# A change to a kernel

A Trainium2 kernel in Tile for eight cores. Each change is traced through the code before it is run; then its result is given, and at the end why.

## The inputs

From the reference program:

~~~python
D_MODEL = 1024
BATCH = 1
SEQ = 512
DEPTH = 2
MEM_LEN = 256
GRID_W = 64
CHUNK = 128
Q_BLOCK = 128
EPS = 1e-6
GM_GROUPS = 4
GM_GROUP_DIM = 128
GM_WIDTH = GM_GROUPS * GM_GROUP_DIM
HEAD_DIM = 64
N_Q_HEADS = 8
N_KV_HEADS = 2
Q_PER_KV = N_Q_HEADS // N_KV_HEADS
ATT_WIDTH = N_Q_HEADS * HEAD_DIM
KV_WIDTH = N_KV_HEADS * HEAD_DIM
ROPE_THETA = 10000.0
MIX_WIDTH = GM_WIDTH + ATT_WIDTH
IN_WIDTH = 2 * GM_WIDTH + ATT_WIDTH + 2 * KV_WIDTH
SPLITS = (GM_WIDTH, 2 * GM_WIDTH, 2 * GM_WIDTH + ATT_WIDTH, 2 * GM_WIDTH + ATT_WIDTH + KV_WIDTH)
X_HEADS = 4
X_HEAD_DIM = D_MODEL // X_HEADS
N_EXPERTS = 16
EC_FACTOR = 2
EXPERT_FF = 1024
kernel_name = 'hybrid_gmlp_gqa_ec_encoder'
_drawn_inputs = setup_float32
def setup_float32(seed: int = 0) -> dict:
    key = jax.random.key(0)
    ks = jax.random.split(key, 24)
    def nrm(k, shape, scale):
        return jax.random.normal(k, shape, jnp.float32) * scale
    def gain(k, shape):
        return 1.0 + 0.05 * jax.random.normal(k, shape, jnp.float32)
    L, D = DEPTH, D_MODEL
    return {
        'x': nrm(ks[0], (BATCH, SEQ, D), 1.0),
        'mem': nrm(ks[1], (BATCH, MEM_LEN, D), 1.0),
        'mix_norm_g': gain(ks[2], (L, D)),
        'w_in': nrm(ks[3], (L, D, IN_WIDTH), D ** -0.5),
        'gm_v_norm_g': gain(ks[4], (L, GM_WIDTH)),
        'gm_w_s': nrm(ks[5], (L, GM_GROUPS, CHUNK, CHUNK), CHUNK ** -0.5),
        'gm_b_s': gain(ks[6], (L, GM_GROUPS, CHUNK)),
        'q_norm_g': gain(ks[7], (L, HEAD_DIM)),
        'k_norm_g': gain(ks[8], (L, HEAD_DIM)),
        'branch_norm_g': gain(ks[9], (L, 2, GM_WIDTH)),
        'w_out': nrm(ks[10], (L, MIX_WIDTH, D), MIX_WIDTH ** -0.5),
        'xattn_norm_g': gain(ks[11], (L, D)),
        'mem_norm_g': gain(ks[12], (D,)),
        'xattn_w_q': nrm(ks[13], (L, D, D), D ** -0.5),
        'xattn_w_kv': nrm(ks[14], (L, D, 2 * D), D ** -0.5),
        'xattn_w_o': nrm(ks[15], (L, D, D), D ** -0.5),
        'ffn_norm_g': gain(ks[16], (L, D)),
        'w_router': nrm(ks[17], (L, D, N_EXPERTS), D ** -0.5),
        'w_gate': nrm(ks[18], (L, N_EXPERTS, D, EXPERT_FF), D ** -0.5),
        'w_up': nrm(ks[19], (L, N_EXPERTS, D, EXPERT_FF), D ** -0.5),
        'w_down': nrm(ks[20], (L, N_EXPERTS, EXPERT_FF, D), EXPERT_FF ** -0.5),
        'final_norm_g': gain(ks[21], (D,)),
    }
def setup_float32(seed=0):
    import zlib
    import numpy as np
    out = dict(_drawn_inputs(seed))
    spreads = {}
    factors = {'xattn_norm_g': 5.971, 'mem_norm_g': 5.861, 'ffn_norm_g': 2.703}
    for name, (base, spread) in spreads.items():
        noise = np.random.default_rng([zlib.crc32(name.encode()), seed]).standard_normal(out[name].shape)
        drawn = base * np.exp(spread * noise) if base else spread * noise
        out[name] = jnp.asarray(drawn.astype(out[name].dtype))
    for name, factor in factors.items():
        out[name] = (out[name] * factor).astype(out[name].dtype)
    return out
def setup_inputs():
    return {k: jnp.asarray(v).astype(jnp.bfloat16) for k, v in setup_float32(0).items()}
~~~

## The kernel

This version passes the check below. Parts that the changes do not touch are left out, as marked.

~~~python
import math
import numpy as np
import concourse.bass as bass
import concourse.tile as tile
from concourse import mybir
D = mybir.dt
F32, F16, BF, F32R = D.float32, D.float16, D.bfloat16, D.float32r
I32 = D.int32
A = mybir.ActivationFunctionType
O = mybir.AluOpType
AX = mybir.AxisListType
G = [list(range(8))]
EPS = 1e-6
P = 128
EXP_SET = "natural_log_exp_and_others"
def input_shard_spec():
    c = ("core_a", "core_b", "hbm")
    return {
        "x": (None, c, None),
        "gm_w_s": (None, None, "hbm", None),
        "gm_b_s": (None, None, "hbm"),
        "w_gate": (None, c, None, None),
        "w_up": (None, c, None, None),
        "w_down": (None, c, None, None),
    }
def _tables():
# ... lines 27 to 31 left out
    C = np.repeat(cs, 2, axis=1).T
    S = np.repeat(sn, 2, axis=1).T.copy()
    S[0::2] *= -1
    rope = np.concatenate([np.tile(C, (2, 1)), np.tile(S, (2, 1))], 1).astype(np.float32)
# ... lines 36 to 39 left out
    i2 = np.tile(np.eye(64, dtype=np.float32), (2, 1))
    u = np.tile(np.triu(np.ones((64, 64), np.float32), 1), (2, 1))
    it = np.tile(np.arange(64, dtype=np.float32), 2)[:, None]
    cst = np.concatenate([ident, perm, blk, i2, u, it], 1).astype(np.float32)
    return rope, cst
def kernel(tc, ins, outs):
# ... lines 46 to 49 left out
    V, S, T, Q = nc.vector, nc.scalar, nc.tensor, nc.sync
    st = {"set": None, "pre": None, "since": []}
    def nosync(frm, to):
        tc.add_manual_dep(frm.ins, to.ins.name, mybir.DependencyInfo(mybir.DependencyClass.NoSync, mybir.DependencyReason.DATA), reason="act table order")
    def use_set(name):
        if st["set"] == name:
            return
        p = S.preload_act_table_set(name)
        for i in st["since"]:
            nosync(p, i)
        if st["pre"] is not None:
            nosync(p, st["pre"])
        st.update(set=name, pre=p, since=[])
    def act(out, in_, func, **kw):
        need = {A.Ln: EXP_SET, A.Exp: EXP_SET, A.Gelu_apprx_tanh: "gelu_apprx_tanh_and_others", A.Silu: "silu_and_others"}.get(func)
        if need:
            use_set(need)
        i = S.activation(out, in_, func, **kw)
        if need:
            nosync(i, st["pre"])
            st["since"].append(i)
        return i
    def mm(out, lhsT, rhs, start, stop, skip=False, **kw):
        return T.matmul(out, lhsT, rhs, start=start, stop=stop, skip_group_check=skip, **kw)
# ... lines 74 to 79 left out
    ):
        pid = nc.partition_id()
        def ps(shape, dtype=F32):
            return pp.tile(shape, dtype, tag="ps", name="ps")
        def wk(shape, dtype, tag, bufs=1):
            return kp.tile(shape, dtype, tag=tag, name=tag, bufs=bufs)
# ... lines 86 to 88 left out
        cst = cp.tile([P, 513], F32, name="cst")
        rope = cp.tile([P, 2, 64], F32, name="rope")
        rope_src = rope_d[:, :].rearrange("p (a t) -> p a t", a=2)
        gls = [cp.tile([64, 128], BF, name=f"gl{i}") for i in range(3)]
        rows, nrow = {}, [0, 0, 0]
        def gload(name, i, n, eng, parts):
            rows[name] = (i, nrow[i])
            for lo, hi, c0, c1, src, v in parts:
                o = gls[i][nrow[i] + lo : nrow[i] + hi, c0:c1]
                eng.dma_start(out=o if v is None else o.rearrange(v[0], **v[1]), in_=src)
            nrow[i] += n
        def rowsof(ap):
            return ap.rearrange("l (c p) -> (l c) p", p=128)
        gload("mix", 0, 16, S, [(0, 16, 0, 128, rowsof(ins["mix_norm_g"][:, :]), None)])
        S.dma_start(out=cst[:], in_=cst_d[:, :])
        for nm, key in (("qn", "q_norm_g"), ("kn", "k_norm_g")):
            src = ins[key][:, :].unsqueeze(1).broadcast_to([2, 2, 64])
            gload(nm, 1, 2, S, [(0, 2, 0, 128, src, ("l (s p) -> l s p", {"s": 2}))])
        gp = nc.gpsimd
        gp.dma_start(out=rope[:], in_=rope_src[:, :, bass.ds(pid * 64, 64)])
        gload("mem", 1, 8, gp, [(0, 8, 0, 128, ins["mem_norm_g"][:].rearrange("(c p) -> c p", p=128), None)])
        gload("gv", 1, 8, gp, [(0, 8, 0, 128, rowsof(ins["gm_v_norm_g"][:, :]), None)])
        bn = ins["branch_norm_g"]
        gload("bg", 1, 8, gp, [(4 * l, 4 * l + 4, 0, 128, bn[l, 0, :].rearrange("(c p) -> c p", p=128), None) for l in range(2)])
        gload("ba", 1, 8, gp, [(4 * l, 4 * l + 4, 0, 128, bn[l, 1, :].rearrange("(s c p) -> c s p", s=2, p=64), ("c (s p) -> c s p", {"s": 2})) for l in range(2)])
        gload("xat", 2, 16, gp, [(0, 16, 0, 128, rowsof(ins["xattn_norm_g"][:, :]), None)])
        gload("ffn", 2, 16, gp, [(0, 16, 0, 128, rowsof(ins["ffn_norm_g"][:, :]), None)])
        gload("fin", 2, 8, gp, [(0, 8, 0, 128, ins["final_norm_g"][:].rearrange("(c p) -> c p", p=128), None)])
        NB = 5
        DEPTH = 4
        sent = []
        def wload(out, in_):
            i = Q.dma_start(out=out, in_=in_)
            if len(sent) >= DEPTH:
                tc.add_manual_dep(i.ins, sent[-DEPTH].ins.name, mybir.DependencyInfo(mybir.DependencyClass.Sync, mybir.DependencyReason.DATA), reason="bound the weight queue")
            sent.append(i)
        W, todo = {}, []
        def grab(src, n=1024):
            t = wp.tile([P, 8, 1024], BF, tag="w", name="w", bufs=NB)
            for k in range(8):
                wload(t[:, k, 0:n], src[:, k, :])
            return t
        def kp_(v):
            return v.rearrange("(k p) n -> p k n", p=128)
        def load_out(l):
            t = wp.tile([P, 8, 1024], BF, tag="w", name="w", bufs=NB)
            src = ins["w_out"][l]
            for k in range(4):
                wload(t[:, k, :], kp_(src)[:, k, :])
            v = src[512:1024, :].rearrange("(s c p) n -> s p c n", s=2, p=64)
            for s in range(2):
                for c in range(2):
                    wload(t[s * 64 : s * 64 + 64, 4 + 2 * c : 6 + 2 * c, :], v[s][:, 2 * c : 2 * c + 2, :])
            return t
        def load_kv(l):
            t = wp.tile([P, 8, 256], BF, tag="wkv", name="wkv", bufs=2)
            v = ins["xattn_w_kv"][l].rearrange("(k p) (s n) -> p k s n", p=128, s=2)
            for s in range(2):
                wload(t[:, :, s * 128 : s * 128 + 128], v[:, :, s, bass.ds(pid * 128, 128)])
            return t
        for l in range(2):
            todo += [
                (("qkv", l), lambda l=l: grab(kp_(ins["w_in"][l])[:, :, 1024:1792], n=768)),
                (("uv", l), lambda l=l: grab(kp_(ins["w_in"][l])[:, :, 0:1024])),
                (("out", l), lambda l=l: load_out(l)),
                (("q", l), lambda l=l: grab(kp_(ins["xattn_w_q"][l]))),
                (("o", l), lambda l=l: grab(kp_(ins["xattn_w_o"][l]))),
            ]
            for nm, e in (("w_gate", 0), ("w_up", 0), ("w_gate", 1), ("w_up", 1), ("w_down", 0), ("w_down", 1)):
                todo.append(((nm, e, l), lambda nm=nm, e=e, l=l: grab(kp_(ins[nm][l, e]))))
        def more(n=1):
            for _ in range(n):
                if todo:
                    key, f = todo.pop(0)
                    W[key] = f()
        more(2)
        mem_in = xp.tile([P, 2, 1024], BF, tag="x2", name="mem_in")
        wload(mem_in[:], ins["mem"][0].rearrange("(c p) f -> p c f", p=128))
        wkvs = [load_kv(0)]
        more(1)
        wkvs.append(load_kv(1))
        ws = wk([64, 8, 128], BF, "vp")
        gp.dma_start(out=ws[:], in_=ins["gm_w_s"][:, :, :, :].rearrange("l g i j -> i (l g) j"))
        bs = cp.tile([P, 8, 64], BF, name="bs")
        gp.dma_start(out=bs[:], in_=ins["gm_b_s"][:, :, :].rearrange("l g i -> (l g i)").unsqueeze(0).broadcast_to([P, 512]))
        wr = cp.tile([P, 16, 16], BF, name="wr")
        gp.dma_start(out=wr[:], in_=ins["w_router"][:, :, :].rearrange("l (k p) e -> p (l k) e", p=128))
        more(2)
        id32, blk32 = cst[:, 0:128], cst[:, 256:384]
        i2, upper, iota = cst[:, 384:448], cst[:, 448:512], cst[:, 512:513]
        def const(dtype, src, m, a, name, n=P):
            t = cp.tile([P, n], dtype, name=name)
            V.tensor_scalar(t[:], src[:, 0:n], m, a, op0=O.mult, op1=O.add)
            return t
        idbf = const(BF, id32, 1.0, 0.0, "idbf")
        o1024 = const(F32R, id32, 0.0, 1.0 / 1024, "o1024")
        o512 = const(F32R, id32, 0.0, 1.0 / 512, "o512")
        b64r = const(F32R, blk32, 1.0 / 64, 0.0, "b64r")
        eps = cp.tile([P, 1], F32, name="eps")
        V.memset(eps[:], EPS)
        xT = cp.tile([P, 8, 64], F32, name="xT")
        xps = ps([P, 8, 64], BF)
        for c in range(8):
            T.transpose(xps[:, c, :], x_in[:, c * 128 : c * 128 + 128], idbf[0:64, 0:64])
        V.tensor_copy(xT[:], xps[:])
        gT = [cp.tile([P, 64], F32, name=f"gT{i}") for i in range(3)]
        def gains(i):
            n = nrow[i]
            gps = ps([P, 64], BF)
            T.transpose(gps[:, 0:n], gls[i][0:n, :], idbf[0:n, 0:n])
            V.tensor_copy(gT[i][:, 0:n], gps[:, 0:n])
        gains(0)
        def gain(name, l, n):
            i, a = rows[name]
            return gT[i][:, a + l * n : a + l * n + n]
        def consts2():
            r = {}
            r["id16"] = const(F16, id32, 1.0, 0.0, "id16")
            r["blkb"] = const(BF, blk32, 1.0, 0.0, "blkb")
            r["halfb"] = const(BF, blk32, 0.5, 0.0, "halfb")
            r["upi"] = cp.tile([P, 64], I32, name="upi")
            V.tensor_copy(r["upi"][:], upper)
            r["ccon"] = cp.tile([P, 512], BF, name="ccon")
            for c in range(8):
                V.memset(r["ccon"][:, c * 64 : c * 64 + 64], c * 0.5)
            r["b1024"] = const(BF, id32, 0.0, 1.0 / 1024, "b1024")
            r["b512"] = const(BF, id32, 0.0, 1.0 / 512, "b512")
# ... lines 216 to 219 left out
            for i in range(8):
                T.transpose(wps[:, i, :], ws[:, i, :], idbf[0:64, 0:64])
            r["wst"] = cp.tile([P, 8, 64], BF, name="wst")
            V.tensor_copy(r["wst"][:], wps[:])
            return r
        km, vm = {}, {}
        ac = [xp.tile([P, 8], F32, name=f"ac{l}") for l in range(2)]
        def exchange(stream, *parts):
            outs_ = [p[0] for p in parts]
            with tc.collective(replica_groups=G, shared_outs=outs_, sems=len(parts), stream=stream) as cc:
                incs = [cc.remote_dma_broadcast_einops(dst, src, remote_sem=s_, **kw) for s_, (dst, src, kw) in zip(cc.sems, parts)]
                for s_, inc, dst in zip(cc.sems, incs, outs_):
                    cc.wait_inc(s_, inc, acquire=[dst])
        def rstd_of(pst, n, tag):
            ln = wk([P, n], F32, tag + "ln")
            act(ln[:], pst, A.Ln, bias=eps[:])
            rs = wk([P, n], F32, tag)
            act(rs[:], ln[:], A.Exp, scale=-0.5)
            return rs
        def col_stats(src, nch, ones):
            sq = wk([P, nch, 64], ones.dtype, "sq")
            S.activation(sq[:], src, A.Square)
            pst = ps([P, 64])
            for c in range(nch):
                mm(pst[:], ones[:], sq[:, c, :], c == 0, c == nch - 1)
            return pst
        def bc(ap, n):
            return ap.unsqueeze(1).broadcast_to([ap.shape[0], n, ap.shape[-1]])
        def gb(g, n=64):
            return g.unsqueeze(2).broadcast_to([g.shape[0], g.shape[1], n])
        def scaled(src, g, nch, ns, tag):
            if ns == 1:
                h = wk([P, nch, 64], F16, tag + "h")
                for a in range(0, nch, 4):
                    V.tensor_tensor(h[:, a : a + 4, :], src[:, a : a + 4, :], gb(g[:, a : a + 4]), op=O.mult)
                return [h]
            xg = wk([P, nch, 64], F32, "xg")
            hi = wk([P, nch, 64], F16, tag + "h")
            lo = wk([P, nch, 64], F16, tag + "l")
            for a in range(0, nch, 4):
                z = slice(a, a + 4)
                V.tensor_tensor(xg[:, z, :], src[:, z, :], gb(g[:, z]), op=O.mult)
                V.tensor_copy(hi[:, z, :], xg[:, z, :])
            for a in range(0, nch, 4):
                z = slice(a, a + 4)
                V.tensor_tensor(lo[:, z, :], xg[:, z, :], hi[:, z, :], op=O.subtract)
            return [hi, lo]
        def split2(src, shape, tag):
            hi, lo = wk(shape, F16, tag), wk(shape, F16, tag + "l")
            V.tensor_copy(hi[:], src)
            V.tensor_tensor(lo[:], src, hi[:], op=O.subtract)
            return [hi, lo]
        def proj(out, lhs, hs, nk=8):
            n = nk * len(hs)
            i = 0
            for h in hs:
                for k in range(nk):
                    mm(out, lhs(k), h[:, k, :], i == 0, i == n - 1)
                    i += 1
        def proj_bank(out, nm, lhs, hs, ks, off=0):
            n = len(hs) * nm * len(ks)
            i = 0
            for h in hs:
                for m in range(nm):
                    for k in ks:
                        mm(out[:, m, :], lhs(m, k), h[:, k - off, :], i == 0, i == n - 1, True)
                        i += 1
        def memory_norm():
            ss = wk([P, 2], F32, "mss")
            for c in range(2):
                junk = wk([P, 1024], F16, "sq")
                S.activation(junk[:], mem_in[:, c, :], A.Square, scale=1.0 / 32, accum_out=ss[:, c : c + 1])
            mcol = rstd_of(ss[:], 2, "mcol")
            mh = xp.tile([P, 2, 8, 256], F16, tag="x3", name="mh")
            g = gain("mem", 0, 8)
            for b in range(2):
                pt = ps([P, 4, 2, 128], BF)
# ... lines 297 to 299 left out
                        T.transpose(pt[:, f, c, :], mem_in[:, c, fc * 128 : fc * 128 + 128], idbf[:])
                ptv = pt[:].rearrange("p f c n -> p f (c n)")
                for f in range(4):
                    fc = b * 4 + f
                    S.activation(mh[:, 0, fc, :], ptv[:, f, :], A.Copy, scale=g[:, fc : fc + 1])
                    V.scalar_tensor_tensor(mh[:, 1, fc, :], ptv[:, f, :], g[:, fc : fc + 1], mh[:, 0, fc, :], op0=O.mult, op1=O.subtract)
            dm = wk([P, 2, 128], F32, "rz")
            for c in range(2):
                V.tensor_scalar(dm[:, c, :], id32, mcol[:, c : c + 1], None, op0=O.mult)
            return mh, dm, mcol
        def memory_row(mem):
            mh, dm, mcol = mem
            pb = ps([P, 256])
            mm(pb[:], C["one128"][:], dm[:].rearrange("p c t -> p (c t)"), True, True)
            mrs = cp.tile([P, 256], F32, name="mrs")
            S.copy(mrs[:], pb[:])
            return mh, mrs, mcol
        def memory_kv(l, wkv, mem):
            mh, mrs, mcol = mem
            nh = 2 if l == 0 else 1
            km[l] = [xp.tile([P, 8, 256], F16, tag=f"km{i}", name="km") for i in range(nh)]
            vm[l] = [xp.tile([P, 8, 2, 128], F16, tag=f"vm{i}", name="vm") for i in range(nh)]
# ... lines 322 to 342 left out
        def layer(l, mid):
            ns = 2 if l == 0 else 1
            AT = F32 if l == 0 else F16
# ... lines 346 to 359 left out
            def qk_norm(pq, n, g, tag):
# ... lines 361 to 371 left out
                act(ms[:], ms[:], A.Exp, scale=-0.5)
                t1 = wk([P, n, 64], F32, tag + "t1")
                V.tensor_tensor(t1[:], qg[:], bc(rope[:, 0, :], n), op=O.mult)
                t2 = wk([P, n, 64], F32, tag + "t2")
                V.tensor_tensor(t2[:], psw[:], bc(rope[:, 1, :], n), op=O.mult)
                V.tensor_tensor(t1[:], t1[:], t2[:], op=O.add)
                return t1, ms
            if l == 0:
                proj(pk[:, 0, :], lambda k: wA[:, k, 512:640], hs)
                proj(pvv[:], lambda k: wA[:, k, 640:768], hs)
                gains(1)
            t1, ms = qk_norm(pk[:], 1, gain("kn", l, 1), "k")
            vvs = wk([P, 64], AT, "vvs")
            V.tensor_tensor(vvs[:], pvv[:], rs[:], op=O.mult)
            kvs = wk([P, ns, 64], F16, "kvs")
            vva = xp.tile([P, 512], AT, tag="vva", name="vva")
            kva = [xp.tile([P, 512], F16, tag=f"kva{i}", name="kva") for i in range(ns)]
            if ns == 1:
                V.tensor_tensor(kvs[:], t1[:], ms[:], op=O.mult)
            else:
                V.tensor_tensor(t1[:], t1[:], ms[:], op=O.mult)
                V.tensor_copy(kvs[:, 0:1, :], t1[:])
                V.tensor_tensor(kvs[:, 1:2, :], t1[:], kvs[:, 0:1, :], op=O.subtract)
            gat = {"repeat": "R p f -> S p (R f)"}
            exchange("kv", (vva[:], vvs[:], gat), *[(kva[i][:], kvs[:, i, :], gat) for i in range(ns)])
            qf = []
            def do_q():
                pq = ps([P, 4, 64])
                for i in range(8 * ns):
                    for c in range(4):
                        for s in range(2):
                            k, a = i % 8, s * 256 + c * 64
                            mm(pq[s * 64 : s * 64 + 64, c, :], wA[:, k, a : a + 64], hs[i // 8][:, k, :], i == 0 and c == 0, i == 8 * ns - 1 and c == 3, True)
                t1, ms = qk_norm(pq[:], 4, gain("qn", l, 1), "q")
                qf.extend(wk([P, 4, 64], F16, f"qf{i}") for i in range(ns))
                if ns == 1:
                    V.tensor_tensor(qf[0][:], t1[:], ms[:], op=O.mult)
                else:
                    V.tensor_tensor(t1[:], t1[:], ms[:], op=O.mult)
                    V.tensor_copy(qf[0][:], t1[:])
                    V.tensor_tensor(qf[1][:], t1[:], qf[0][:], op=O.subtract)
            def do_uv():
                pgv = ps([P, 4, 64])
                proj_bank(pgv, 4, lambda m, k: wB[:, k, 512 + m * 128 : 640 + m * 128], hs, range(8))
                pgu = ps([P, 4, 64])
                proj_bank(pgu, 4, lambda m, k: wB[:, k, m * 128 : m * 128 + 128], hs, range(8))
                gv = wk([P, 4, 64], F32, "gv")
                V.tensor_tensor(gv[:], pgv[:], bc(rs[:], 4), op=O.mult)
                gu = wk([P, 4, 64], F32, "gu")
                V.tensor_tensor(gu[:], pgu[:], bc(rs[:], 4), op=O.mult)
                act(gv[:], gv[:], A.Gelu_apprx_tanh)
                act(gu[:], gu[:], A.Gelu_apprx_tanh)
                if l == 0:
                    C.update(consts2())
                    gains(2)
                pgs = col_stats(gv[:], 4, on512)
                rv = rstd_of(pgs[:], 64, "rsv")
                vn = wk([P, 4, 64], AT, "vn")
                V.tensor_tensor(vn[:], gv[:], bc(rv[:], 4), op=O.mult)
                va = xp.tile([P, 8, 256], AT, tag="x1", name="va")
                exchange("va", (va[:], vn[:].rearrange("p g t -> p (g t)"), {"repeat": "R p f -> S p R f"}))
                return va, gu
            if l == 0:
                do_q()
                va, gu = do_uv()
            else:
                va, gu = do_uv()
                do_q()
            more(2)
            mid(0)
            ka = kva
            idA = id32 if l == 0 else C["id16"][:]
            pvt = ps([P, 4, 128], AT)
            for j in range(4):
                T.transpose(pvt[:, j, :], vva[:, j * 128 : j * 128 + 128], idA)
            vo = [wk([P, 4, 128], AT, f"vo{kv}") for kv in range(2)]
            for kv in range(2):
                a, b = kv * 64, 64 - kv * 64
                V.tensor_scalar(vo[kv][:, :, b : b + 64], bc(id32[:, 0:64], 4), 0.0, 1.0, op0=O.mult, op1=O.add)
                V.tensor_copy(vo[kv][:, :, a : a + 64], pvt[:, :, a : a + 64])
            mx = wk([P, 4], BF, "mx")
            dg = wk([P, 4, 128], BF, "dg")
            pt = [wk([P, 4, 256], AT, f"pt{kv}") for kv in range(2)]
            for i in range(2):
                for kv in range(2):
                    h0 = kv * 64
                    sp = ps([P, 512])
                    mm(sp[:], qf[0][h0 : h0 + 64, 2 * i : 2 * i + 2, :], ka[0][h0 : h0 + 64, :], True, True)
                    ix = kv * 2 + i
                    V.tensor_reduce(mx[:, ix : ix + 1], sp[:], axis=AX.X, op=O.max)
                    V.tensor_scalar(dg[:, ix, :], idbf[:], mx[:, ix : ix + 1], None, op0=O.mult)
            for jp in range(2):
                for kv in range(2):
                    h0 = kv * 64
                    sT = ps([P, 2, 256])
                    for jj in range(2):
                        j = jp * 2 + jj
                        for n, (ki, qi) in enumerate(((0, 0), (0, 1), (1, 0))[: 2 * ns - 1]):
                            mm(sT[:, jj, :], ka[ki][h0 : h0 + 64, j * 128 : j * 128 + 128], qf[qi][h0 : h0 + 64, :, :], jj == 0 and n == 0, False, True)
                    for jj in range(2):
                        for i in range(2):
                            mm(sT[:, jj, i * 128 : i * 128 + 128], C["negb"][:], dg[:, kv * 2 + i, :], False, jj == 1 and i == 1, True)
                    act(pt[kv][:, jp * 2 : jp * 2 + 2, :], sT[:], A.Exp, scale=0.125)
            mid(1)
            vp = wk([P, 4, 2, 64], AT, "vp")
            V.tensor_copy(vp[:].rearrange("p g r t -> p r g t"), va[:, bass.ds((pid // 2) * 2, 2), :].rearrange("p r (g t) -> p r g t", g=4))
            pv2 = ps([P, 4, 128], AT)
            for g in range(4):
                T.transpose(pv2[:, g, :], vp[:, g, :, :], idA)
            vs = [wk([P, 4, 128], F16, f"vtk{i}") for i in range(ns)]
            V.tensor_copy(vs[0][:], pv2[:])
# ... lines 483 to 485 left out
            for g in range(4):
                for i, v in enumerate(vs):
                    mm(pmx[:, g, :], v[:, g, :], C["wst"][:, l * 4 + g, :], i == 0, i == ns - 1)
            gm = wk([P, 4, 64], F32, "gm")
            V.tensor_tensor(gm[:], pmx[:], gb(gain("gv", l, 4)), op=O.mult)
            V.tensor_tensor(gm[:], gm[:], bs[:, l * 4 : l * 4 + 4, :], op=O.add)
            V.tensor_tensor(gm[:], gm[:], gu[:], op=O.mult)
            po = [ps([P, 256]) for _ in range(2)]
            for kv in range(2):
                for j in range(4):
                    mm(po[kv][:], vo[kv][:, j, :], pt[kv][:, j, :], j == 0, j == 3)
            rz = wk([P, 256], F32, "rz")
            for kv in range(2):
                a, b = kv * 64, 64 - kv * 64
                act(rz[a : a + 64, :], po[kv][b : b + 64, :], A.Ln)
            act(rz[:], rz[:], A.Exp, scale=-1.0)
            at = wk([P, 4, 64], F32, "at")
            for kv in range(2):
                a = kv * 64
                V.tensor_tensor(at[a : a + 64].rearrange("p c t -> p (c t)"), po[kv][a : a + 64, :], rz[a : a + 64, :], op=O.mult)
            def branch(src, g, k0, tag):
                pb = col_stats(src[:], 4, on512)
                hb = scaled(src, g, 4, ns, "mg" + tag)
                rb = rstd_of(pb[:], 64, "rb" + tag)
                pw = ps([P, 8, 64])
                proj_bank(pw, 8, lambda m, k: W["out", l][:, k, m * 128 : m * 128 + 128], hb, range(k0, k0 + 4), off=k0)
                u = wk([P, 8, 64], F32, "xg")
                V.tensor_tensor(u[:], pw[:], bc(rb[:], 8), op=O.mult)
                V.tensor_tensor(xT[:], xT[:], u[:], op=O.add)
            branch(gm, gain("bg", l, 4), 0, "g")
            branch(at, gain("ba", l, 4), 4, "a")
            more()
            hs = scaled(xT, gain("xat", l, 8), 8, ns, "h")
            pq2 = ps([P, 8, 64])
            if l == 0:
                pst = col_stats(xT[:], 8, on1024)
            proj_bank(pq2, 8, lambda m, k: W["q", l][:, k, m * 128 : m * 128 + 128], hs, range(8))
            if l == 1:
                pst = col_stats(xT[:], 8, on1024)
            rs = rstd_of(pst[:], 64, "rsx")
            more()
            if ns == 1:
                q2 = [wk([P, 8, 64], F16, "q2")]
                V.tensor_tensor(q2[0][:], pq2[:], bc(rs[:], 8), op=O.mult)
            else:
                q32 = wk([P, 8, 64], F32, "xg")
                V.tensor_tensor(q32[:], pq2[:], bc(rs[:], 8), op=O.mult)
                q2 = split2(q32[:], [P, 8, 64], "q2")
            psx = ps([P, 2, 256])
# ... lines 535 to 568 left out
            for vi, pi in prods:
                for h in range(4):
                    for dh in range(2):
                        for kc in range(2):
                            n += 1
                            mm(po2[:, h, dh, :], vm[l][vi][:, 2 * h + dh, kc, :], px[pi][:, kc, h * 64 : h * 64 + 64], n == 1, n == 16 * len(prods), True)
            rz2 = wk([P, 4, 64], F32, "rz")
            act(rz2[:], psm[:].rearrange("p (h t) -> p h t", h=4), A.Ln)
            act(rz2[:], rz2[:], A.Exp, scale=-1.0)
            rzb = rz2[:].unsqueeze(2).broadcast_to([P, 4, 2, 64])
            if l == 0:
                o32 = wk([P, 4, 2, 64], F32, "xg")
                V.tensor_tensor(o32[:], po2[:], rzb, op=O.mult)
                oxv = split2(o32[:].rearrange("p h d t -> p (h d) t"), [P, 8, 64], "ox")
            else:
                ox = wk([P, 4, 2, 64], F16, "ox")
                V.tensor_tensor(ox[:], po2[:], rzb, op=O.mult)
                oxv = [ox[:].rearrange("p h d t -> p (h d) t")]
            pwo = ps([P, 8, 64])
            proj_bank(pwo, 8, lambda m, k: W["o", l][:, k, m * 128 : m * 128 + 128], oxv, range(8))
            V.tensor_tensor(xT[:], xT[:], pwo[:], op=O.add)
            more()
            def token_stats(lo):
                pcol = ps([P, 2])
                if lo:
                    sqb = wk([P, 8, 64], BF, "sq")
                    S.activation(sqb[:], xT[:], A.Square)
                    for k in range(8):
                        for o in range(2):
                            mm(pcol[o * 64 : o * 64 + 64, :], sqb[:, k, :], C["b1024"][:, 0:2], k == 0, k == 7)
                else:
                    sqd = wk([P, 8, 128], F32R, "pt1")
                    S.activation(sqd[:, :, 0:64], xT[:], A.Square)
                    gp.tensor_tensor(sqd[:, :, 64:128], xT[:], xT[:], op=O.mult)
                    for k in range(8):
                        mm(pcol[:], sqd[:, k, :], o1024[:, 0:2], k == 0, k == 7)
                return rstd_of(pcol[:, 0:1], 1, "rst")
            def token_major(h, dtype, rcol, idt, tag, after=(), pdt=F16):
                pht = [ps([64, 512], pdt) for _ in range(2)]
                for c in range(8):
                    T.transpose(pht[c // 4][:, c % 4 * 128 : c % 4 * 128 + 128], h[:, c, :], idt)
                ht = [wk([64, 512], dtype, tag + str(n)) for n in range(2)]
                i = [
                    V.tensor_scalar(ht[0][:], pht[0][:], rcol[0:64, :], None, op0=O.mult),
                    S.activation(ht[1][:], pht[1][:], A.Copy, scale=rcol[0:64, :]),
                ]
                for a, b in zip(i, after):
                    nosync(a, b)
                return ht
            TS["stats"], TS["major"] = token_stats, token_major
            hs = scaled(xT, gain("ffn", l, 8), 8, 2, "h")
            plg = ps([P, 16])
            def logits(i):
                for k in range(8):
                    for o in range(2):
                        mm(plg[o * 64 : o * 64 + 64, :], hs[i][:, k, :], wr[:, l * 8 + k, :], k == 0 and i == 0, k == 7 and i == 1)
            logits(0)
            rcol = token_stats(l == 1)
            logits(1)
            nmx = wk([P, 1], F32, "nmx")
            V.tensor_reduce(nmx[:], plg[:], axis=AX.X, op=O.max, negate=True)
            V.tensor_tensor(nmx[:], nmx[:], rcol[:], op=O.mult)
            ex = wk([P, 16], F32, "ex")
            sm = wk([P, 1], F32, "sm")
            a_ex = act(ex[:], plg[:], A.Exp, scale=rcol[:], bias=nmx[:], accum_out=sm[:])
            V.reciprocal(sm[:], sm[:])
            af = wk([P, 8], F32, f"af{l}")
            ev = ex[:].rearrange("p (s e) -> p e s", e=2)
            for o in range(2):
                V.tensor_scalar(af[o * 64 : o * 64 + 64, :], ev[o * 64 : o * 64 + 64, o, :], sm[o * 64 : o * 64 + 64, :], None, op0=O.mult)
            a_af = V.tensor_scalar(af[:].bitcast(I32), af[:].bitcast(I32), -2, None, op0=O.bitwise_and)
            exchange("ac", (ac[l][:], af[:], {"rearrange": "R p S -> S p R"}))
            ht = token_major(hs[0], F16, rcol, C["id16"][:], "ht", (a_af, a_ex))
            ha = xp.tile([P, 2, 4, 512], F16, tag="x2", name="ha")
            exchange("ha", *[(ha[:, n], ht[n][:], {"repeat": "R (j p) f -> S (R p) j f", "sizes": {"j": 4, "p": 16}}) for n in range(2)])
            mid(2)
            acl = ac[l]
            da = wk([P, 8, 64], F32, "qg")
            V.tensor_tensor(da[:], bc(i2, 8), gb(acl[:]), op=O.mult)
            par = ps([P, 512])
            mm(par[:], blk32, da[:].rearrange("p r t -> p (r t)"), True, True)
            ar = wk([P, 512], F32, "qt1")
            S.copy(ar[:], par[:])
            up = wk([P, 8], F32, "up")
            V.tensor_scalar(up[:].bitcast(I32), acl[:].bitcast(I32), 1, None, op0=O.bitwise_or)
            thr = wk([P, 8, 64], F32, "qt2")
            V.tensor_tensor(thr[:].bitcast(I32), gb(acl[:]).bitcast(I32), bc(C["upi"][:], 8), op=O.bitwise_or)
            prk = ps([P, 512])
            mm(prk[:], C["blkb"][:], C["ccon"][:], True, False, True)
            gd = wk([P, 512], BF, "gd")
            V.tensor_tensor(gd[:], ar[:], thr[:].rearrange("p r t -> p (r t)"), op=O.is_lt)
            mm(prk[:], C["blkb"][:], gd[:], False, False, True)
            for n in range(7):
                R = 7 - n
# ... lines 663 to 665 left out
                R = n
# ... lines 667 to 694 left out
            for e in range(2):
                wg, wu = W["w_gate", e, l], W["w_up", e, l]
                xe = [xs[:, :, e * 64 : e * 64 + 64]]
                pg = ps([P, 8, 64])
                proj_bank(pg, 8, lambda m, k: wg[:, k, m * 128 : m * 128 + 128], xe, range(8))
                act(sl[:], pg[:], A.Silu)
                for b in range(2):
                    pu = ps([P, 4, 64])
                    proj_bank(pu, 4, lambda m, k: wu[:, k, (4 * b + m) * 128 : (4 * b + m) * 128 + 128], xe, range(8))
                    V.tensor_tensor(z[:, 4 * b : 4 * b + 4, e * 64 : e * 64 + 64], sl[:, 4 * b : 4 * b + 4, :], pu[:], op=O.mult)
                more(2)
            pa = xp.tile([P, 8, 512], F16, tag="x1", name="pa")
            pt_ = xp.tile([P, 8, 8, 64], F16, tag="x3", name="pt_")
            pav = pa[:].rearrange("p s f -> p (s f)")
            ptv = pt_[:].rearrange("p s c t -> p (s c t)")
            pieces = []
            ya = wk([P, 4, 256], F16, "pt0")
            for c0, c1 in ((0, 4), (4, 6), (6, 8)):
                nch = c1 - c0
                src = ptv[:, c0 * 512 : c1 * 512]
                dst = pav[:, c0 * 512 : c1 * 512].rearrange("p (s f) -> p s f", s=8)
                pieces.append((dst, src, {"rearrange": "R p (S f) -> S p R f"}, c0, nch))
                sv = src.rearrange("p (s c t) -> p s c t", s=8, c=nch)
                for b in range(c0 // 2, c1 // 2):
                    py = ps([P, 256])
                    for k in range(8):
                        for e in range(2):
                            mm(py[e * 64 : e * 64 + 64, :], z[:, k, e * 64 : e * 64 + 64], W["w_down", e, l][:, k, b * 256 : b * 256 + 256], k == 0, k == 7)
                    y = ya[:, b, :]
                    if b % 2 == 0:
                        V.tensor_scalar(y, py[:], gate[:], None, op0=O.mult)
                    else:
                        S.activation(y, py[:], A.Copy, scale=gate[:])
                    for i in range(2):
                        c = 2 * b + i
                        pc = ps([P, 512])
                        mm(pc[:], y[:, i * 128 : i * 128 + 128], dt4, True, True)
                        (V.tensor_copy if i == 0 else S.copy)(sv[:, :, c - c0, :], pc[:].rearrange("p (s t) -> p s t", s=8))
            more(2)
            exchange("pa", *[p[:3] for p in pieces])
            for dst, src, kw, c0, nch in pieces:
                psum = ps([P, nch, 64])
                for R in range(8):
                    mm(psum[:], C["id16"][:], dst[:, R, :], R == 0, R == 7)
                V.tensor_tensor(xT[:, c0 : c0 + nch, :], xT[:, c0 : c0 + nch, :], psum[:], op=O.add)
        C, TS, M = {}, {}, {}
        def mid0(i):
            if i == 0:
                M["m"] = memory_norm()
            if i == 1:
                M["m"] = memory_row(M["m"])
                memory_kv(0, wkvs[0], M["m"])
            if i == 2:
                memory_kv(1, wkvs[1], M["m"])
# ... lines 749 to 756 left out
        oa = wp.tile([64, 2, 8, 512], BF, tag="w", name="w", bufs=NB)
# ... lines 758 to 761 left out
~~~

## The check

Each version is built for the chip and then run in the instruction-level simulator with its race detector on. The run must end, and the outputs must be finite and agree with the reference within bounds. A version can fail by a data race, a semaphore race, a deadlock, NaN or inf, wrong values, a read of memory that it has not written, or a refusal by the build. The simulator fills memory that was never written with NaN and refuses most reads of bytes that still belong to an earlier tile. Tile gives a tile its slot at its first write; tiles of one tag take their slots in the order in which the code first writes them, while other ready work may be reordered; a deadlock over slots is found when the kernel is built.

## Change 1, to the kernel above

~~~diff
--- before.py
+++ after.py
@@ -117,8 +117,11 @@
         NB = 5
         DEPTH = 4
         sent = []
+        hold = []
         def wload(out, in_):
             i = Q.dma_start(out=out, in_=in_)
+            while hold:
+                tc.add_manual_dep(i.ins, hold.pop().ins.name, mybir.DependencyInfo(mybir.DependencyClass.Sync, mybir.DependencyReason.DATA), reason="let the exchange go first")
             if len(sent) >= DEPTH:
                 tc.add_manual_dep(i.ins, sent[-DEPTH].ins.name, mybir.DependencyInfo(mybir.DependencyClass.Sync, mybir.DependencyReason.DATA), reason="bound the weight queue")
             sent.append(i)
@@ -127,6 +130,11 @@
             t = wp.tile([P, 8, 1024], BF, tag="w", name="w", bufs=NB)
             for k in range(8):
                 wload(t[:, k, 0:n], src[:, k, :])
+            return t
+        def grab_cols(src):
+            t = wp.tile([P, 8, 1024], BF, tag="w", name="w", bufs=NB)
+            for b in range(4):
+                wload(t[:, :, b * 256 : b * 256 + 256], src[:, :, b * 256 : b * 256 + 256])
             return t
         def kp_(v):
             return v.rearrange("(k p) n -> p k n", p=128)
@@ -155,24 +163,27 @@
                 (("o", l), lambda l=l: grab(kp_(ins["xattn_w_o"][l]))),
             ]
             for nm, e in (("w_gate", 0), ("w_up", 0), ("w_gate", 1), ("w_up", 1), ("w_down", 0), ("w_down", 1)):
-                todo.append(((nm, e, l), lambda nm=nm, e=e, l=l: grab(kp_(ins[nm][l, e]))))
-        def more(n=1):
+                todo.append(((nm, e, l), lambda nm=nm, e=e, l=l: (grab_cols if nm == "w_down" else grab)(kp_(ins[nm][l, e]))))
+        def more(n=1, after=None):
+            if after is not None and todo:
+                hold.append(after)
             for _ in range(n):
                 if todo:
                     key, f = todo.pop(0)
                     W[key] = f()
-        more(2)
+        more(1)
         mem_in = xp.tile([P, 2, 1024], BF, tag="x2", name="mem_in")
         wload(mem_in[:], ins["mem"][0].rearrange("(c p) f -> p c f", p=128))
+        more(1)
+        ws = wk([64, 8, 128], BF, "vp")
+        wload(ws[:], ins["gm_w_s"][:, :, :, :].rearrange("l g i j -> i (l g) j"))
+        bs = cp.tile([P, 8, 64], BF, name="bs")
+        wload(bs[:], ins["gm_b_s"][:, :, :].rearrange("l g i -> (l g i)").unsqueeze(0).broadcast_to([P, 512]))
         wkvs = [load_kv(0)]
         more(1)
+        wr = cp.tile([P, 16, 16], BF, name="wr")
+        wload(wr[:], ins["w_router"][:, :, :].rearrange("l (k p) e -> p (l k) e", p=128))
         wkvs.append(load_kv(1))
-        ws = wk([64, 8, 128], BF, "vp")
-        gp.dma_start(out=ws[:], in_=ins["gm_w_s"][:, :, :, :].rearrange("l g i j -> i (l g) j"))
-        bs = cp.tile([P, 8, 64], BF, name="bs")
-        gp.dma_start(out=bs[:], in_=ins["gm_b_s"][:, :, :].rearrange("l g i -> (l g i)").unsqueeze(0).broadcast_to([P, 512]))
-        wr = cp.tile([P, 16, 16], BF, name="wr")
-        gp.dma_start(out=wr[:], in_=ins["w_router"][:, :, :].rearrange("l (k p) e -> p (l k) e", p=128))
         more(2)
         id32, blk32 = cst[:, 0:128], cst[:, 256:384]
         i2, upper, iota = cst[:, 384:448], cst[:, 448:512], cst[:, 512:513]
@@ -206,6 +217,9 @@
             r["id16"] = const(F16, id32, 1.0, 0.0, "id16")
             r["blkb"] = const(BF, blk32, 1.0, 0.0, "blkb")
             r["halfb"] = const(BF, blk32, 0.5, 0.0, "halfb")
+            r["fold"] = cp.tile([P, 128], F32, name="fold")
+            for o in range(2):
+                V.tensor_copy(r["fold"][:, o * 64 : o * 64 + 64], i2)
             r["upi"] = cp.tile([P, 64], I32, name="upi")
             V.tensor_copy(r["upi"][:], upper)
             r["ccon"] = cp.tile([P, 512], BF, name="ccon")
@@ -387,13 +401,17 @@
             vva = xp.tile([P, 512], AT, tag="vva", name="vva")
             kva = [xp.tile([P, 512], F16, tag=f"kva{i}", name="kva") for i in range(ns)]
             if ns == 1:
-                V.tensor_tensor(kvs[:], t1[:], ms[:], op=O.mult)
+                kv_last = V.tensor_tensor(kvs[:], t1[:], ms[:], op=O.mult)
             else:
                 V.tensor_tensor(t1[:], t1[:], ms[:], op=O.mult)
                 V.tensor_copy(kvs[:, 0:1, :], t1[:])
                 V.tensor_tensor(kvs[:, 1:2, :], t1[:], kvs[:, 0:1, :], op=O.subtract)
             gat = {"repeat": "R p f -> S p (R f)"}
             exchange("kv", (vva[:], vvs[:], gat), *[(kva[i][:], kvs[:, i, :], gat) for i in range(ns)])
+            if l == 0:
+                mid(0)
+            else:
+                more(2, after=kv_last)
             qf = []
             def do_q():
                 pq = ps([P, 4, 64])
@@ -438,7 +456,6 @@
                 va, gu = do_uv()
                 do_q()
             more(2)
-            mid(0)
             ka = kva
             idA = id32 if l == 0 else C["id16"][:]
             pvt = ps([P, 4, 128], AT)
@@ -472,7 +489,6 @@
                         for i in range(2):
                             mm(sT[:, jj, i * 128 : i * 128 + 128], C["negb"][:], dg[:, kv * 2 + i, :], False, jj == 1 and i == 1, True)
                     act(pt[kv][:, jp * 2 : jp * 2 + 2, :], sT[:], A.Exp, scale=0.125)
-            mid(1)
             vp = wk([P, 4, 2, 64], AT, "vp")
             V.tensor_copy(vp[:].rearrange("p g r t -> p r g t"), va[:, bass.ds((pid // 2) * 2, 2), :].rearrange("p r (g t) -> p r g t", g=4))
             pv2 = ps([P, 4, 128], AT)
@@ -509,11 +525,19 @@
                 rb = rstd_of(pb[:], 64, "rb" + tag)
                 pw = ps([P, 8, 64])
                 proj_bank(pw, 8, lambda m, k: W["out", l][:, k, m * 128 : m * 128 + 128], hb, range(k0, k0 + 4), off=k0)
-                u = wk([P, 8, 64], F32, "xg")
-                V.tensor_tensor(u[:], pw[:], bc(rb[:], 8), op=O.mult)
-                V.tensor_tensor(xT[:], xT[:], u[:], op=O.add)
-            branch(gm, gain("bg", l, 4), 0, "g")
-            branch(at, gain("ba", l, 4), 4, "a")
+                return pw, rb
+            def residual(pw, rb):
+                for a in range(0, 8, 4):
+                    z4 = slice(a, a + 4)
+                    u = wk([P, 4, 64], F32, "gm" if a else "rz")
+                    V.tensor_tensor(u[:], pw[:, z4, :], bc(rb[:], 4), op=O.mult)
+                    V.tensor_tensor(xT[:, z4, :], xT[:, z4, :], u[:], op=O.add)
+            bg_ = branch(gm, gain("bg", l, 4), 0, "g")
+            ba_ = branch(at, gain("ba", l, 4), 4, "a")
+            if l == 0:
+                mid(1)
+            residual(*bg_)
+            residual(*ba_)
             more()
             hs = scaled(xT, gain("xat", l, 8), 8, ns, "h")
             pq2 = ps([P, 8, 64])
@@ -587,7 +611,6 @@
             pwo = ps([P, 8, 64])
             proj_bank(pwo, 8, lambda m, k: W["o", l][:, k, m * 128 : m * 128 + 128], oxv, range(8))
             V.tensor_tensor(xT[:], xT[:], pwo[:], op=O.add)
-            more()
             def token_stats(lo):
                 pcol = ps([P, 2])
                 if lo:
@@ -597,11 +620,14 @@
                         for o in range(2):
                             mm(pcol[o * 64 : o * 64 + 64, :], sqb[:, k, :], C["b1024"][:, 0:2], k == 0, k == 7)
                 else:
-                    sqd = wk([P, 8, 128], F32R, "pt1")
-                    S.activation(sqd[:, :, 0:64], xT[:], A.Square)
-                    gp.tensor_tensor(sqd[:, :, 64:128], xT[:], xT[:], op=O.mult)
-                    for k in range(8):
-                        mm(pcol[:], sqd[:, k, :], o1024[:, 0:2], k == 0, k == 7)
+                    sqf = wk([P, 8, 64], F32R, "sq")
+                    S.activation(sqf[:], xT[:], A.Square)
+                    pp2 = ps([P, 2])
+                    for k in range(4):
+                        mm(pp2[:], sqf[:, 2 * k : 2 * k + 2, :], o1024[:, 0:2], k == 0, k == 3)
+                    half = wk([P, 2], F32, "half")
+                    V.tensor_copy(half[:], pp2[:])
+                    mm(pcol[:], C["fold"][:], half[:], True, True)
                 return rstd_of(pcol[:, 0:1], 1, "rst")
             def token_major(h, dtype, rcol, idt, tag, after=(), pdt=F16):
                 pht = [ps([64, 512], pdt) for _ in range(2)]
@@ -637,6 +663,7 @@
             for o in range(2):
                 V.tensor_scalar(af[o * 64 : o * 64 + 64, :], ev[o * 64 : o * 64 + 64, o, :], sm[o * 64 : o * 64 + 64, :], None, op0=O.mult)
             a_af = V.tensor_scalar(af[:].bitcast(I32), af[:].bitcast(I32), -2, None, op0=O.bitwise_and)
+            more(1, after=a_af)
             exchange("ac", (ac[l][:], af[:], {"rearrange": "R p S -> S p R"}))
             ht = token_major(hs[0], F16, rcol, C["id16"][:], "ht", (a_af, a_ex))
             ha = xp.tile([P, 2, 4, 512], F16, tag="x2", name="ha")
@@ -707,30 +734,33 @@
             pt_ = xp.tile([P, 8, 8, 64], F16, tag="x3", name="pt_")
             pav = pa[:].rearrange("p s f -> p (s f)")
             ptv = pt_[:].rearrange("p s c t -> p (s c t)")
-            pieces = []
             ya = wk([P, 4, 256], F16, "pt0")
+            pieces, home = [], {}
             for c0, c1 in ((0, 4), (4, 6), (6, 8)):
-                nch = c1 - c0
                 src = ptv[:, c0 * 512 : c1 * 512]
                 dst = pav[:, c0 * 512 : c1 * 512].rearrange("p (s f) -> p s f", s=8)
-                pieces.append((dst, src, {"rearrange": "R p (S f) -> S p R f"}, c0, nch))
-                sv = src.rearrange("p (s c t) -> p s c t", s=8, c=nch)
-                for b in range(c0 // 2, c1 // 2):
-                    py = ps([P, 256])
-                    for k in range(8):
-                        for e in range(2):
-                            mm(py[e * 64 : e * 64 + 64, :], z[:, k, e * 64 : e * 64 + 64], W["w_down", e, l][:, k, b * 256 : b * 256 + 256], k == 0, k == 7)
-                    y = ya[:, b, :]
-                    if b % 2 == 0:
-                        V.tensor_scalar(y, py[:], gate[:], None, op0=O.mult)
-                    else:
-                        S.activation(y, py[:], A.Copy, scale=gate[:])
-                    for i in range(2):
-                        c = 2 * b + i
-                        pc = ps([P, 512])
-                        mm(pc[:], y[:, i * 128 : i * 128 + 128], dt4, True, True)
-                        (V.tensor_copy if i == 0 else S.copy)(sv[:, :, c - c0, :], pc[:].rearrange("p (s t) -> p s t", s=8))
-            more(2)
+                pieces.append((dst, src, {"rearrange": "R p (S f) -> S p R f"}, c0, c1 - c0))
+                for c in range(c0, c1):
+                    home[c] = src.rearrange("p (s c t) -> p s c t", s=8, c=c1 - c0)[:, :, c - c0, :]
+            def down(b):
+                py = ps([P, 256])
+                for k in range(8):
+                    for e in range(2):
+                        mm(py[e * 64 : e * 64 + 64, :], z[:, k, e * 64 : e * 64 + 64], W["w_down", e, l][:, k, b * 256 : b * 256 + 256], k == 0, k == 7)
+                if b % 2 == 0:
+                    V.tensor_scalar(ya[:, b, :], py[:], gate[:], None, op0=O.mult)
+                else:
+                    S.activation(ya[:, b, :], py[:], A.Copy, scale=gate[:])
+            def combine(b):
+                for i in range(2):
+                    pc = ps([P, 512])
+                    mm(pc[:], ya[:, b, i * 128 : i * 128 + 128], dt4, True, True)
+                    (V.tensor_copy if i == 0 else S.copy)(home[2 * b + i], pc[:].rearrange("p (s t) -> p s t", s=8))
+            down(0)
+            for b in range(1, 4):
+                down(b)
+                combine(b - 1)
+            combine(3)
             exchange("pa", *[p[:3] for p in pieces])
             for dst, src, kw, c0, nch in pieces:
                 psum = ps([P, nch, 64])
~~~

### Trace

1. The hunks, in order.
 - `hold` and `wload`: an optional extra Sync edge on the next weight load.
 - `grab_cols`: the `w_down` tile filled by four column loads instead of eight row loads; tag "w", NB=5.
 - `more(n, after)`, with the start order regrouped; `ws` (tag "vp"), `bs` and `wr` move from the gpsimd queue to `wload`.
 - `fold`, a new [128,128] F32 constant.
 - `kv_last`; `mid(0)` moves up to just after the "kv" exchange for layer 0; layer 1 gets `more(2, after=kv_last)`.
 - Both old calls `mid(0)` and `mid(1)` go; for l == 0, `mid(1)` now follows both `branch` calls.
 - `branch` returns `pw, rb`; `residual` adds in halves through tags "rz" and "gm".
 - `more()` after `pwo` goes; `more(1, after=a_af)` comes before the "ac" exchange.
 - `token_stats(False)`: tag "sq", PSUM `pp2`, new tag "half".
 - `down`/`combine` replace the nested loop; `more(2)` before "pa" goes.

2. Do the weight tiles still arrive in time? The list is qkv, uv, out, q, o, then wg0, wu0, wg1, wu1, wd0, wd1 for each layer. The start takes 1+1+1+2 = 5 tiles, filling NB=5. In layer 0, `more(2)` gives wg0 and wu0, two single calls give wg1 and wu1, `more(1, after=a_af)` gives wd0, and the expert loop gives wd1, qkv1, then uv1, out1. At the start of layer 1, `more(2, after=kv_last)` gives q1 and o1, before `W["q", l]` and `W["o", l]` are read. In effect wg0 replaces qkv0, wd1 replaces wg0, q1 replaces wd0. The replaced tile's readers come earlier in the code each time, so this closes.

3. Can the `hold` edge hang? In layer 1 `hold` takes `kv_last`, defined exactly where ns == 1, and the first load of q1 pops it. `a_af` needs the router, whose weights precede wd0. Nothing that `a_af` or `kv_last` needs is loaded behind the held load. The argument order `i.ins, ….ins.name` matches that of the `sent[-DEPTH]` edge. Closed.

4. Are `ws`, `bs` and `wr` written before use? `ws` is read in `consts2` and `bs` in the `gm` add, both later and under the same names. `ws` is the first tile of tag "vp", and the later `vp` comes after its last read. Closed.

5. Is `memory_norm` early enough for its gains? It reads `gain("mem", 0, 8)`, a row of `gls[1]`; `gains(1)` runs in the `if l == 0` block before `exchange("kv", ...)`. `mem_in` was loaded at the start. Its writes include `dm = wk([P, 2, 128], F32, "rz")`, and `wk` has bufs=1, so `dm` holds the only "rz" slot until its last reader has run.

6. Who reads `dm`, and when? `memory_norm` returns it as part of `M["m"]`. The reader is `memory_row`: `mm(pb[:], C["one128"][:], dm[:]...)`, reached by `mid0` at `i == 1`. Previously `mid(1)` stood before `vp`, ahead of the attention's `rz`. Now the code order for layer 0 is: `dm` written; attention scores; `rz = wk([P, 256], F32, "rz")`; `act(rz[a : a + 64, :], po[kv]..., A.Ln)`; `at`; `branch(gm)`; `branch(at)`; `mid(1)` with the read of `dm`. So the second tile of a one-slot tag is written before the first tile's last reader in the code.

7. Could reordering save it, with the `pb` matmul moved ahead of `rz`'s first write? The operands allow that: `dm` and `C["one128"]` do not depend on `rz` (the line creating `one128` is left out). But `pb = ps([P, 256])` is a tile of tag "ps", and tiles of one tag are first written in code order. Before `pb` the code first writes, under "ps", the `pst` of `col_stats(src[:], 4, on512)` in `branch(at, ...)`, and then that branch's `pw`.

8. What do those two tiles need? `pst` needs `sq`, the square of `at`. `pw` needs `hb = scaled(at, ...)`. `at` is `po * rz`, so it needs `rz` written. The chain is therefore:
 - `rz`'s first write waits for the release of `dm`;
 - that release waits for the `pb` matmul;
 - `pb`'s first write comes after the first writes of `pst` and `pw` of `branch(at)`;
 - these wait for `at`, which waits for `rz`.
 This is a closed cycle. The number of PSUM buffers does not open it, since the order within the tag is enough.

9. Does anything printed break the cycle? `wk`'s default `bufs=1` applies to both "rz" calls, as neither passes `bufs`. The `residual` tiles under "rz" come later still and do not help. The call passing `mid0` to layer 0 is in omitted lines 749 to 756, but `mid0` is the only printed callback that fills `M["m"]`, and it is written for steps 0, 1 and 2 of one layer. The finding stands: a slot deadlock, found when the kernel is built.

10. Is `residual` itself sound? `u` is [P,4,64] F32, 1024 bytes, under "rz" and "gm". The `gm` tile's readers are in `branch(gm)`, already past, and `rz`'s reader is `at`. The halves 0:4 and 4:8 cover `xT`. Both are Vector instructions with one PSUM input. Closed.

11. Does the new `token_stats` compute the same sum? For k in 0..3 the stationary operand `sqf[:, 2*k : 2*k+2, :]` has 2×64 = 128 columns, so `pp2` row o·64+t holds the even or odd chunks' sum over 1024. `fold` has a one where row and column agree modulo 64, so `pcol` adds both halves onto both 64-row blocks. `half` is F32 in SBUF, legal as a moving operand beside an F32 `fold`. `C["fold"]` is written in `consts2`, called in layer 0's `do_uv` well before. Values are right.

12. Does the `down`/`combine` split lose a block? The order is down 0, 1, combine 0, down 2, combine 1, down 3, combine 2, combine 3. `home` has all c from 0 to 7, from spans (0,4), (4,6), (6,8), and `home[2*b+i]` matches the old `sv[:, :, c - c0, :]`. `ya` is written per b before its read, and the "pa" exchange follows all eight copies. Column loads of `w_down` fill 4 × 256 = 1024 columns of all eight k. Closed.

13. Weighing: the weight order, constants, statistics and down projection hold. The only fault found is the move of `mid(1)` behind the attention's `rz` while `dm` keeps the single "rz" slot. It lies on every schedule that keeps the "ps" and "rz" order, and it is met at the build, before any value is computed. The forecast is a deadlock over slots.

Verdict before the run: it deadlocks (chance of passing: 4 in 100).

### Result

The version deadlocked.

~~~text
concourse.bass_interp.DeadlockException: Deadlock detected!
Tile rz_854 (needed by I-855, InstActivation from kernel.py::67) is waiting for a slot of tag 'rz' (without tag= or offset=, a tile's tag is its name) of pool 'work' (bufs=1); all of that tag's slots are held by rz_368.
Tile w_1118 (needed by I-1119, InstDMACopy from kernel.py::122) is waiting for a slot of tag 'w' (without tag= or offset=, a tile's tag is its name) of pool 'wts' (bufs=5); all of that tag's slots are held by w_165, w_179, w_188, w_723, w_732.
If the tiles on a line above must be live at the same time, raise bufs= for their tag or give some of them another tag.
Core 0, ins I-857, InstActivation from kernel.py::67 deadlocked waiting for instruction I-856, InstActivation from kernel.py::67 to complete in instruction I-857
Core 0, ins I-857, InstActivation from kernel.py::67 deadlocked waiting for instruction I-855, InstActivation from kernel.py::67 to complete in instruction I-857
Core 0, ins I-859, InstTensorTensor from kernel.py::521 deadlocked waiting for instruction I-855, InstActivation from kernel.py::67 to complete in instruction I-859
Core 0, ins I-859, InstTensorTensor from kernel.py::521 deadlocked waiting for instruction I-857, InstActivation from kernel.py::67 to complete in instruction I-859
Core 0, ins I-944, InstActivation from kernel.py::255 deadlocked waiting for instruction I-859, InstTensorTensor from kernel.py::521 to complete in instruction I-944
Core 0, ins I-944, InstActivation from kernel.py::255 deadlocked waiting for instruction I-860, InstTensorTensor from kernel.py::521 to complete in instruction I-944
Core 0, ins I-946, InstMatmult from kernel.py::73 deadlocked waiting for instruction I-944, InstActivation from kernel.py::255 to complete in instruction I-946
Core 0, ins I-947, InstMatmult from kernel.py::73 deadlocked waiting for i
~~~

## Trying a fix

Steps 5 to 9 found this: `rz_368` is `dm`, `rz_854` the attention's `rz`, and `w_1118` only waits behind them. `dm` needs a 1024-byte slot unused between `mid(0)` and `mid(1)`; tag "ox" supplies one, keeping the moved `mid(1)`.

~~~diff
--- before.py
+++ after.py
@@ -318,5 +318,5 @@
                     S.activation(mh[:, 0, fc, :], ptv[:, f, :], A.Copy, scale=g[:, fc : fc + 1])
                     V.scalar_tensor_tensor(mh[:, 1, fc, :], ptv[:, f, :], g[:, fc : fc + 1], mh[:, 0, fc, :], op0=O.mult, op1=O.subtract)
-            dm = wk([P, 2, 128], F32, "rz")
+            dm = wk([P, 2, 128], F32, "ox")
             for c in range(2):
                 V.tensor_scalar(dm[:, c, :], id32, mcol[:, c : c + 1], None, op0=O.mult)
~~~

The attention's `rz` no longer waits for `dm`. The printed writers of "ox" come after `po2`, behind `memory_row`, and are 8 × 64 F16 values, 1024 bytes, the size of `dm`, so the pool should not grow. A left-out line may use "ox" earlier, and left-out lines of `memory_kv` now run with two `pw` banks held. Both risks look small, but later faults may have been hidden. Chance of passing: 84 in 100.

The patched version passed the check.

The run confirms that `dm`'s place in tag "rz" closed the cycle and that no other fault shows; it was not run on a chip. The patch cures the fault for the check and gives up no part of the change. That "ox" is unused between `mid(0)` and `mid(1)` was partly a guess at left-out lines. The part of `w_1118` is likely rather than proven.

## Why change 1 failed

The rule that decides the case is Tile's. A slot is taken at a tile's first write, and tiles of one tag are first written in code order, so neither the one "rz" slot nor the order within "ps" gives way. In the kernel before the change, `mid(1)` stood before `vp`, ahead of the attention's `rz`. The last read of `dm` therefore waited for nothing that needed its slot.

On a chip. The build stops while the instructions are being ordered, so no program exists and nothing reaches a chip.

The trace in hindsight. The forecast was right, and by the real cause. Step 6 decided it; steps 7 and 8 closed the cycle through tag "ps". Two details are false. Step 5 calls `gain("mem", 0, 8)` a row of `gls[1]`; it is eight columns of `gT[1]`, which `gains(1)` transposes from eight rows of `gls[1]`, and the order that the step relies on holds. Step 10 gives both Vector instructions of `residual` one PSUM input, but only the multiply reads PSUM, through `pw`; the add into `xT` reads SBUF alone. The conclusion of step 10 stands, since neither has two PSUM inputs. Step 9 rested on left-out lines for the call that passes `mid0` to layer 0; the held slot bears the assumption out. The patched version carries the same weight order, statistics and down projection, so its pass supports the doubts closed in steps 2, 3, 4, 10, 11 and 12; the check shows no second fault in it.

To carry over. When a change moves a call that reads a one-slot scratch tile further down, list every later tile of that tag that the code first writes before the new place. Then check whether the moved read waits for any of them, be it through its operands or through the order or the slots of the tag that its output belongs to. With more slots, the same holds for the later tile that needs the held slot.
